# A change to a kernel

A Trainium2 kernel in raw Bass. Each change is traced through the code before it is run; then its result is given, and at the end why.

## The inputs

From the reference program:

~~~python
D_MODEL = 2048
BATCH = 1
SEQ = 256
DEPTH = 2
N_MIXERS = 2
NORM_EPS = 1e-6
ATT_HEADS = 16
ATT_HEAD_DIM = D_MODEL // ATT_HEADS
ATT_WIDTH = ATT_HEADS * ATT_HEAD_DIM
MOBA_BLOCK = 256
MOBA_TOPK = 3
MOBA_QCHUNK = 16
ROPE_THETA = 10000.0
MLSTM_HEADS = 8
MLSTM_V_WIDTH = 2 * D_MODEL
MLSTM_V_DIM = MLSTM_V_WIDTH // MLSTM_HEADS
MLSTM_QK_DIM = MLSTM_V_DIM // 2
MLSTM_QK_WIDTH = MLSTM_HEADS * MLSTM_QK_DIM
MLSTM_CONV = 4
MLSTM_CHUNK = 64
MLSTM_IN_WIDTH = 2 * MLSTM_QK_WIDTH + 3 * MLSTM_V_WIDTH + 2 * MLSTM_HEADS
kernel_name = "hybrid_moba_mlstm_adaln"
_drawn_inputs = setup_inputs
def setup_inputs(seed: int = 0) -> dict:
    key = jax.random.key(seed)
    ks = jax.random.split(key, 16)
    d = D_MODEL
    n_att = (DEPTH + 1) // 2
    n_ml = DEPTH // 2
    nrm = jax.random.normal
    x = nrm(ks[0], (BATCH, SEQ, d), jnp.float32)
    c = nrm(ks[1], (BATCH, d), jnp.float32)
    norm_w = 1.0 + 0.02 * nrm(ks[2], (DEPTH, d), jnp.float32)
    ada_w = nrm(ks[3], (DEPTH, d, 3 * d), jnp.float32) * d ** -0.5
    ada_b = 0.02 * nrm(ks[4], (DEPTH, 3 * d), jnp.float32)
    att_w_in = nrm(ks[5], (n_att, d, 4 * ATT_WIDTH), jnp.float32) * d ** -0.5
    att_q_norm = 1.0 + 0.02 * nrm(ks[6], (n_att, ATT_HEAD_DIM), jnp.float32)
    att_k_norm = 1.0 + 0.02 * nrm(ks[7], (n_att, ATT_HEAD_DIM), jnp.float32)
    att_w_out = nrm(ks[8], (n_att, ATT_WIDTH, d), jnp.float32) * ATT_WIDTH ** -0.5
    mlstm_w_in = nrm(ks[9], (n_ml, d, MLSTM_IN_WIDTH), jnp.float32) * d ** -0.5
    i_bias = 0.1 * nrm(ks[10], (n_ml, MLSTM_HEADS), jnp.float32)
    f_bias = 3.0 + 3.0 * jax.random.uniform(ks[11], (n_ml, MLSTM_HEADS), jnp.float32)
    mlstm_gate_b = jnp.concatenate([i_bias, f_bias], axis=-1)
    mlstm_conv_w = nrm(ks[12], (n_ml, MLSTM_CONV, 2 * MLSTM_QK_WIDTH), jnp.float32) * MLSTM_CONV ** -0.5
    mlstm_norm_w = 1.0 + 0.02 * nrm(ks[13], (n_ml, MLSTM_V_WIDTH), jnp.float32)
    mlstm_w_out = nrm(ks[14], (n_ml, MLSTM_V_WIDTH, d), jnp.float32) * MLSTM_V_WIDTH ** -0.5
    return {"x": x, "c": c, "norm_w": norm_w, "ada_w": ada_w, "ada_b": ada_b,
            "att_w_in": att_w_in, "att_q_norm": att_q_norm, "att_k_norm": att_k_norm,
            "att_w_out": att_w_out, "mlstm_w_in": mlstm_w_in, "mlstm_gate_b": mlstm_gate_b,
            "mlstm_conv_w": mlstm_conv_w, "mlstm_norm_w": mlstm_norm_w, "mlstm_w_out": mlstm_w_out}
def setup_inputs(seed=0):
    import zlib
    import numpy as np
    out = dict(_drawn_inputs(seed))
    spreads = {}
    factors = {'norm_w': 6.063, 'att_q_norm': 8.0, 'att_k_norm': 8.0, 'mlstm_norm_w': 8.0}
    for name, (base, spread) in spreads.items():
        noise = np.random.default_rng([zlib.crc32(name.encode()), seed]).standard_normal(out[name].shape)
        drawn = base * np.exp(spread * noise) if base else spread * noise
        out[name] = __import__('jax').numpy.asarray(drawn.astype(out[name].dtype))
    for name, factor in factors.items():
        out[name] = (out[name] * factor).astype(out[name].dtype)
    return out
~~~

## The kernel

This version passes the check below. Parts that the changes do not touch are left out, as marked.

~~~python
from contextlib import ExitStack
import concourse.bass as bass
from concourse import mybir
ALU = mybir.AluOpType
ACT = mybir.ActivationFunctionType
AX = mybir.AxisListType
F32 = mybir.dt.float32
F32R = mybir.dt.float32r
BF16 = mybir.dt.bfloat16
P = 128
D = 2048
SEQ = 256
NT = SEQ // P
KT = D // P
EPS = 1e-6
H0, HD = 16, 128
G0 = 4
# ... lines 18 to 25 left out
NC = 512
KG = 2
UNIT = KT // KG
BODY = 5 * UNIT
HEAD = 4 * UNIT
LEAD = 5
ADA_SLOTS = 4
CHUNKS = D // NC
Q_, K_, V_, Z_, O_ = range(5)
# ... lines 35 to 46 left out
START = sum(len(b) for b in BLOCKS0)
GROUP0 = [0, START, START + 3 * UNIT, START + 7 * UNIT]
LAST0 = GROUP0[G0 - 1] + BODY
# ... lines 50 to 56 left out
NG0 = len(ORDER0)
# ... lines 58 to 60 left out
GATE_STEP, F_ROW = 24, 64
# ... lines 62 to 65 left out
def build(nc, x, c, norm_w, ada_w, ada_b, att_w_in, att_q_norm, att_k_norm, att_w_out,
# ... lines 67 to 76 left out
    with ctx:
# ... lines 78 to 82 left out
        h_hi = sb("h_hi", [P, KT, SEQ], F32R)
# ... lines 84 to 86 left out
        stream = sb("stream", [P, NT, D])
        ada_raw = sb("ada_raw", [P, ADA_SLOTS, 2, NC])
# ... lines 89 to 91 left out
        scale_c = sb("scale_c", [P, 2, KT])
        shift_c = sb("shift_c", [P, 2, KT])
# ... lines 94 to 117 left out
        xn = part(0, 4096, "p (t n) -> p t n", t=NT)
# ... lines 119 to 124 left out
        h_full = part(4096, 1024, "p (b n) -> p b n", b=2)
# ... lines 126 to 130 left out
        v0 = part(5120, 1024, "p (t n) -> p t n", t=NT)
        p0 = part(7168, 1536, "p (h n) -> p h n", h=HG)
        dump0 = part(7168, 1024, "p (t h d) -> p t h d", t=NT, h=HG)
        y0 = part(8704, 1024, "p (t n) -> p t n", t=NT)
# ... lines 135 to 140 left out
        xnT = stream[:].rearrange("p t n -> p (t n)").rearrange("p (k s) -> p k s", s=SEQ)
# ... lines 142 to 161 left out
        xsq = stat[:, 0:8].rearrange("p (t c) -> p t c", t=NT)
# ... lines 163 to 190 left out
        def sem(name):
            return ctx.enter_context(nc.semaphore(name))
        consts_in, rows_in, norms_in, gates_in = (sem(n) for n in (
            "consts_in", "rows_in", "norms_in", "gates_in"))
        x_in, x_again, ones_set, rows_turned = (sem(n) for n in (
            "x_in", "x_again", "ones_set", "rows_turned"))
        cond_ready, rows_out, masks_ready, rope_table = (sem(n) for n in (
            "cond_ready", "rows_out", "masks_ready", "rope_table"))
        pad_zeroed, half_set, hi_ready, lo_ready = (sem(n) for n in (
            "pad_zeroed", "half_set", "hi_ready", "lo_ready"))
        granule_used, ada_tile, ada_bias_in, ada_summed = (sem(n) for n in (
            "granule_used", "ada_tile", "ada_bias_in", "ada_summed"))
        gate_out, mod_out, bias_zeroed, in_evac = (sem(n) for n in (
            "gate_out", "mod_out", "bias_zeroed", "in_evac"))
        out_part, out_evac, xsq_ready, xss_ready = (sem(n) for n in (
            "out_part", "out_evac", "xsq_ready", "xss_ready"))
        xrs_step, xn_act, xn_dve, ht_done = (sem(n) for n in (
            "xrs_step", "xn_act", "xn_dve", "ht_done"))
        h_act, h_ready, rope_part, rope_done = (sem(n) for n in (
            "h_act", "h_ready", "rope_part", "rope_done"))
        qk_rs_step, qkt_done, qkT_ready, s0_done = (sem(n) for n in (
            "qk_rs_step", "qkt_done", "qkT_ready", "s0_done"))
        max_step, p0_ready, inv0_ready, pt0_done = (sem(n) for n in (
            "max_step", "p0_ready", "inv0_ready", "pt0_done"))
        pT0_ready, pv0_done, y_done, yt_done = (sem(n) for n in (
            "pT0_ready", "pv0_done", "y_done", "yt_done"))
        y_hi_ready, y_lo_ready, gate_hi_ready, gate_lo_ready = (sem(n) for n in (
            "y_hi_ready", "y_lo_ready", "gate_hi_ready", "gate_lo_ready"))
        gates_done, g_step, g_act, gate_zeroed = (sem(n) for n in (
            "gates_done", "g_step", "g_act", "gate_zeroed"))
        row_step, a_stored, a_in, bc_masked = (sem(n) for n in (
            "row_step", "a_stored", "a_in", "bc_masked"))
        m_done, mask_step = (sem(n) for n in ("m_done", "mask_step"))
        neg_m_ready, floor_ready, conv_step, qk1_ready = (sem(n) for n in (
            "neg_m_ready", "floor_ready", "conv_step", "qk1_ready"))
        s1_done, d1_ready, p1_ready, den_step = (sem(n) for n in (
            "s1_done", "d1_ready", "p1_ready", "den_step"))
        pt1_done, pT1_ready, pv1_done, sq1_ready = (sem(n) for n in (
            "pt1_done", "pT1_ready", "pv1_done", "sq1_ready"))
        coef_step, y_part, x1_step, x1_chunk = (sem(n) for n in (
# ... lines 231 to 238 stand in the diff
        ada_in = [ctx.enter_context(nc.semaphore(f"ada_in{i}")) for i in range(ADA_SLOTS)]
        def wait(eng, sem, value):
            if not isinstance(value, int) or value > 0:
                eng.wait_ge(sem, value)
        def number(it, c):
            return it * BODY + c
        def fills(it, c):
            return it * (BODY // LEAD) + (c // LEAD + 1)
        MOD, GATE = 0, 1
        ADA_LATE = 4 * KT
# ... lines 249 to 255 stand in the diff
                  (3, 55, z_added, 4))
        SUM_GATE0 = [(129, 3), (130, 2), (148, 3), (149, 2)]
        def takes0():
            at = {}
            spans = ((-LEAD, 14, KT), (9, 2, 5), (11, 10, 11), (21, 2, 5), (23, 13, 11), (40, 105, 6 * KT))
            n = KT
            for first, places, count in spans:
                for a in range(count):
                    at.setdefault(first + a * places // count, []).append(n)
                    n += 1
            return at
        TAKES0 = takes0()
        def ada_at(count, span):
            at = {}
# ... lines 270 to 279 stand in the diff
            elif g == 0 and u < V_:
                a = u
            elif g == 0 and u == V_:
                return mixes[0]
            elif in_parts(u, g):
                if r < 6 and not (g == 1 and u == Z_ and r >= 4) or (u, g) == (Z_, 0):
                    return mixes[1]
                a = (u, g) == (Z_, 2)
            else:
                a = u + (g < 3)
            return both[a % 2]
        def load_raw(sp, it, c, src, tiles=KG):
            wait(sp, lo_ready, number(it, c) - LEAD + 1)
            sp.dma_start(raw[:, c % LEAD, :].rearrange("p (t n) -> p t n", t=tiles), src
                         ).then_inc(raw_in[c % LEAD], 16)
# ... lines 295 to 310 left out
        def load_ada(sp, n):
            if n < ADA_GATE0:
                kind, layer, b = MOD, n // ADA_LATE, n % ADA_LATE // KT
            else:
                kind, layer, b = GATE, (n - ADA_GATE0) // (2 * KT), (n - ADA_GATE0) // KT % 2
            cols = [slice(0, 2), slice(b * NC, (b + 1) * NC)] if kind == MOD else \
                [slice(2, 3), slice(b * 2 * NC, (b + 1) * 2 * NC)]
            if n % KT == 0:
                wait(sp, ada_tile, n - KT + 1)
                bias = ada_bias[0:1] if kind == MOD else ada_bias[0:1].rearrange("p s n -> p (s n)")
# ... lines 321 to 325 left out
            sp.dma_start(dst, ada[layer][:, n % KT, cols[0], cols[1]]).then_inc(ada_in[n % ADA_SLOTS], 16)
        def sp_group1(sp, it, at={}):
            for i in range(BODY):
                if i < HEAD:
                    load_in1(sp, it + 1, it, NG0 + HEAD + i, i)
                else:
                    load_out(sp, w_out1, it, it, NG0 + HEAD + i, i - HEAD)
                for a in at.get(i - LEAD, []):
                    load_ada(sp, ADA_GATE1 + KT + a)
        def sp_program(sp):
# ... lines 336 to 338 left out
            sp.dma_start(stream[:], x_v).then_inc(x_in, 16)
# ... lines 340 to 349 left out
            for i in range(-LEAD, NG0 - LEAD):
# ... lines 351 to 353 left out
                if i == START:
                    for j, row in enumerate((0, F_ROW)):
                        sp.dma_start(gate_b[row:row + H1, :],
                                     mlstm_gate_b[0, j * H1:(j + 1) * H1].rearrange("(h o) -> h o", o=1)
                                     ).then_inc(gates_in, 16)
                    sp.dma_start(gate_w[:], w_in1[:, :, 2 * QK1 + 3 * VW1:]).then_inc(gates_in, 16)
            sp.wait_ge(ada_tile, ADA_GATE1)
            for q in range(CHUNKS):
# ... lines 362 to 372 stand in the diff
            base = NG0 + HEAD + (H1 - 1) * BODY
            for q in range(UNIT):
                load_out(sp, w_out1, H1 - 1, 0, base + q, q)
            for q in range(CHUNKS):
                sp.wait_ge(out_evac, 2 + CHUNKS * (G0 + H1 - 1) + q + 1)
                sp.dma_start(out_v[:, :, q * NC:(q + 1) * NC], stream[:, :, q * NC:(q + 1) * NC]
                             ).then_inc(stored, 16)
            sp.wait_ge(stored, 16 * CHUNKS)
        def hi(act, it, c):
            act.wait_ge(raw_in[c % LEAD], fills(it, c) * 16)
            wait(act, granule_used, number(it, c) - LEAD + 1)
            act.activation(w_hi[:, c % LEAD, :], raw[:, c % LEAD, :], ACT.Copy).then_inc(hi_ready, 1)
        def norm_act(act, layer):
            for q in range(CHUNKS):
                if layer == 0:
# ... lines 388 to 394 stand in the diff
            for q in range(CHUNKS):
                if layer == 1 and q > 1:
                    h_make(act, 1, 2 * (q - 2))
                    h_make(act, 1, 2 * (q - 2) + 1)
                act.activation(xn[:, 0, q * NC:(q + 1) * NC], stream[:, 0, q * NC:(q + 1) * NC],
                               ACT.Copy, scale=xrs[:, 0:1]).then_inc(xn_act, 1)
        def turn_bank(layer, q):
            return mix[q % 4] if layer or q < 4 else proj[q // 2 % 2][q % 2]
        def xnT_evac(act, q):
            act.wait_ge(ht_done, q + 1)
            act.activation(xnT[:, 2 * q:2 * q + 2, :].rearrange("p k s -> p (k s)"), turn_bank(0, q)[:], ACT.Copy
                           ).then_inc(xnT_act, 1)
        def mod_evac0(act, b):
            act.wait_ge(ada_summed, b + 1)
            act.activation(shift_c[:, 0, 4 * b:4 * b + 4], mix[3][:, 0:4], ACT.Copy)
            act.wait_ge(norm_out, 1)
            for kt in range(4 * b, 4 * b + 4):
                op = act.activation(scale_c[:, 0, kt:kt + 1], mix[3][:, 4 + kt % 4:5 + kt % 4], ACT.Identity,
                                    scale=norm_c[:, kt:kt + 1], bias=norm_c[:, kt:kt + 1])
            op.then_inc(mod_out, 1)
        def h_make(act, layer, q):
# ... lines 416 to 431 stand in the diff
        def z_copy(act, j, c):
            act.wait_ge(granule_used, c + 1)
            act.activation(parts[j], mixes[1][:], ACT.Copy).then_inc(z_copied, 1)
        def z_silu(act):
            for g in range(G0 - 1):
                act.wait_ge(z_added, 6 + g)
                act.activation(z0[g], z0[g], ACT.Silu).then_inc(z_ready, 1)
# ... lines 439 to 441 left out
        def qk_evac(act, g, u, c):
            act.wait_ge(granule_used, c + 1)
# ... lines 444 to 452 left out
        def vz_evac(act, g, u, c, dst, func=ACT.Copy):
            act.wait_ge(granule_used, c + 1)
            act.activation(dst, pair0(u, g, UNIT - 1)[:], func).then_inc(in_evac, 1)
        def copy_evac(act, u, end, dst, func=ACT.Copy):
            act.wait_ge(granule_used, end)
            act.activation(dst, both[u % 2][:], func).then_inc(in_evac, 1)
        def qkT_evac(act, g):
            act.wait_ge(qkt_done, g + 1)
            for i in range(2):
                op = act.activation(qkT[:, 2 * i:2 * i + 2].rearrange("p h s t -> p h (s t)"), mixes[i][:], ACT.Copy)
            op.then_inc(qkT_ready, 1)
        def exp0(act, g):
            act.wait_ge(max_step, 2 * g + 2)
            for h in range(HG):
                for t in range(NT):
                    a, b = (0, P) if t == 0 else (P, 3 * P)
                    i = t * HG + h
                    op = act.activation(p0[:, h, a:b], mix[h][:, a:b], ACT.Exp, scale=q_scale[:, i:i + 1],
                                        bias=neg_max[:, i:i + 1], accum_out=row_sum[:, i:i + 1])
            op.then_inc(p0_ready, 1)
        def pT0_evac(act, g):
            act.wait_ge(pt0_done, g + 1)
            for i in range(2):
                op = act.activation(pT0[:, 2 * i:2 * i + 2, :], mixes[i][:, :, 0:3 * P], ACT.Copy)
            op.then_inc(pT0_ready, 1)
        def y_hi_act(act, n, scales=None, y_hi=y_hi[:]):
            act.wait_ge(yt_done, n + 1)
            if scales is None:
                op = act.activation(y_hi.rearrange("p (a f) s -> p a (f s)", a=2), mixes[1][:], ACT.Copy)
            else:
                for f in range(4):
                    op = act.activation(y_hi[:, f, :], mix[2 + f // 2][:, (f % 2) * SEQ:(f % 2 + 1) * SEQ], ACT.Copy,
                                        scale=vnorm_c[:, bass.ds(scales * 4 + f, 1)])
            op.then_inc(y_hi_ready, 1)
# ... lines 487 to 498 left out
        def decay1(act, h):
# ... lines 500 to 502 left out
            for t in range(NT):
                a, b = (0, P) if t == 0 else (P, 3 * P)
                op = act.activation(decay[:, a:b], a_bc_flat[:, bass.ds(h * 384 + a, b - a)], ACT.Exp,
                                    bias=neg_m_flat[:, bass.ds(h + t * H1, 1)])
# ... lines 507 to 526 left out
        def run(eng, prepare, it, base, n, tasks, start=0):
            for i in range(start, n):
                prepare(eng, it, base + i + LEAD)
                for task in tasks.get(i, []):
                    task()
# ... lines 532 to 537 left out
        def gate_tasks(fn, places, b0):
            return {p: [lambda j=j, bank=bank: fn(bank, b0 + j)] for j, (p, bank) in enumerate(places)}
        def act_program(act):
            act.wait_ge(consts_in, 16)
            act.activation(mask_b[:], const[:, C_MASK:C_MASK + P], ACT.Copy)
            act.activation(ident_b[:], ident, ACT.Copy).then_inc(masks_ready, 1)
# ... lines 544 to 550 stand in the diff
                {i: [lambda b=b: mod_evac0(act, b), lambda b=b: h_make(act, 0, 2 * b), lambda b=b: h_make(act, 0, 2 * b + 1)]
                 for i, b in SUM_AFTER.items()},
                {i: [lambda j=j, i=i: z_copy(act, j, i)] for j, i in Z_COPIES},
                {41: [lambda: q_evac(act, 0, 41)], 43: [lambda: qk_evac(act, 0, 1, 43)],
                 45: [lambda: vz_evac(act, 0, V_, 45, v0)], 51: [lambda: qkT_evac(act, 0)],
                 54: [lambda: exp0(act, 0)], 58: [lambda: pT0_evac(act, 0)], 60: [lambda: z_silu(act)],
# ... lines 557 to 567 stand in the diff
            run(act, hi, 0, 0, NG0, layer0, -LEAD)
            norm_act(act, 1)
            for q in range(4, UNIT):
                h_make(act, 1, q)
            run(act, hi, 0, NG0, HEAD, merged(
                {5: [lambda: gates_evac(act), lambda: gates_log(act)], 6: [lambda: a_store(act)],
                 7: [lambda: a_spread(act)], 10: [lambda: floor_exp(act)]},
                act_group1(act, 0, 0, NG0),
# ... lines 576 to 588 left out
        def lo(dve, it, c):
            dve.wait_ge(hi_ready, number(it, c) + 1)
            dve.tensor_tensor(w_lo[:, c % LEAD, :], raw[:, c % LEAD, :], w_hi[:, c % LEAD, :].bitcast(F32),
                              ALU.subtract).then_inc(lo_ready, 1)
        def take_ada(dve, n):
# ... lines 594 to 599 left out
            else:
                if n >= ADA_GATE1:
                    dve.wait_ge(gate_summed, 2 * ((n - ADA_GATE1) // KT + 1))
# ... lines 603 to 606 left out
            dve.scalar_tensor_tensor(out=sum_, in0=w, scalar=cond[:, t:t + 1], in1=other,
                                     op0=ALU.mult, op1=ALU.add).then_inc(ada_tile, 1)
        def mod_evac(dve, bank, k, layer, b):
            dve.wait_ge(ada_summed, k + 1)
            at = slice(b * 4 + layer * KT, b * 4 + layer * KT + 4)
# ... lines 612 to 627 stand in the diff
            for q in range(CHUNKS):
                if layer == 1 and q > 1:
                    h_rest(dve, 1, 2 * (q - 2))
                    h_rest(dve, 1, 2 * (q - 2) + 1)
                dve.tensor_scalar(xn[:, 1, q * NC:(q + 1) * NC], stream[:, 1, q * NC:(q + 1) * NC],
# ... lines 633 to 638 stand in the diff
        def rope_tables(dve):
            dve.wait_ge(norms_in, 48)
            half = HD // 2
            for i in range(2):
                for t in range(NT):
                    dve.tensor_tensor(rope_a[:, i, t, :], trig[:, 0, t, :], qk_norm[:, i, :], ALU.mult)
                    dve.tensor_tensor(rope_b[:, i, t, 0:half], trig[:, 1, t, 0:half], qk_norm[:, i, half:HD], ALU.mult)
                    op = dve.tensor_tensor(rope_b[:, i, t, half:HD], trig[:, 1, t, half:HD], qk_norm[:, i, 0:half],
                                           ALU.mult)
            op.then_inc(rope_table, 1)
        def rope(dve, g, u):
# ... lines 650 to 654 left out
            src, dst = qk_in[:, u], rot[:, u]
# ... lines 656 to 674 left out
        def max0(dve, g):
            dve.wait_ge(s0_done, g + 1)
            for h in range(HG):
                for t in range(NT):
                    a, b = (0, P) if t == 0 else (P, 3 * P)
                    dve.reduce_max(row_max[:, t * HG + h:t * HG + h + 1], mix[h][:, a:b], AX.X)
            dve.tensor_scalar(q_scale, qk_rs[:, 0:8], SCALE0, None, ALU.mult).then_inc(max_step, 1)
            dve.wait_ge(max_step, 2 * g + 1)
            dve.scalar_tensor_tensor(out=neg_max, in0=row_max, scalar=-1.0, in1=q_scale,
                                     op0=ALU.mult, op1=ALU.mult).then_inc(max_step, 1)
        def inv0(dve, g):
            dve.wait_ge(p0_ready, g + 1)
            dve.reciprocal(inv_sum, row_sum).then_inc(inv0_ready, 1)
        def y0_out(dve, g):
# ... lines 689 to 692 left out
            else:
                dve.wait_ge(z_ready, g + 1)
# ... lines 695 to 702 left out
        def y_lo_dve(dve, n, scales=None, y_hi=y_hi[:], y_lo=y_lo[:]):
            dve.wait_ge(y_hi_ready, n + 1)
            if scales is None:
                halves = "p (a f) s -> p a (f s)"
                op = dve.tensor_tensor(y_lo.rearrange(halves, a=2), mixes[1][:],
                                       y_hi.rearrange(halves, a=2).bitcast(F32), ALU.subtract)
            else:
                for f in range(4):
                    src = mix[2 + f // 2][:, (f % 2) * SEQ:(f % 2 + 1) * SEQ]
                    op = dve.scalar_tensor_tensor(out=y_lo[:, f, :], in0=src, scalar=vnorm_c[:, bass.ds(scales * 4 + f, 1)],
                                                  in1=y_hi[:, f, :].bitcast(F32), op0=ALU.mult, op1=ALU.subtract)
            op.then_inc(y_lo_ready, 1)
        def gate_both(q):
            return gate[:, q * NC:(q + 1) * NC].rearrange("p (o n) -> p o n", o=1).to_broadcast([P, NT, NC])
        def out_evac0(dve, o, q, c):
            dve.wait_ge(granule_used, c + 1)
            dve.wait_ge(out_evac, o * CHUNKS + (q + 2))
            x_q = stream[:, :, q * NC:(q + 1) * NC]
            dve.tensor_tensor(x_q, pair0(O_, o, 2 * q)[:], x_q, ALU.add).then_inc(out_evac, 1)
        def out_evac1(dve, o, q, end):
            dve.wait_ge(granule_used, end)
            dve.wait_ge(out_evac, o * CHUNKS + (q + 2))
            dve.tensor_tensor(scaled, both[q % 2][:], gate_both(q), ALU.mult).then_inc(out_part, 1)
# ... lines 726 to 737 stand in the diff
            for j in range(4):
                w = conv_flat[:, bass.ds(h * (2 * TAPS) + ((j // 2) * (QK1 // P) + j % 2) * TAPS + tap, 1)]
                src = qk_pad[:, j, tap:tap + SEQ]
                if tap == 0:
                    op = dve.tensor_scalar(cv[:, j, :], src, w, None, ALU.mult)
                else:
                    dve.wait_ge(conv_step, h * 16 + (4 * tap + j - 3))
                    op = dve.scalar_tensor_tensor(out=cv[:, j, :], in0=src, scalar=w, in1=cv[:, j, :],
# ... lines 746 to 779 left out
        def gate_part(g, i):
            first = i * F_ROW
# ... lines 782 to 814 left out
        def floor_exp(act):
            act.wait_ge(m_done, 1)
            act.activation(neg_m_flat, mix[2][:, 0:16], ACT.Copy, scale=-1.0).then_inc(neg_m_ready, 1)
            act.activation(floor_m[:].rearrange("p t h -> p (t h)"), mix[2][:, 16:32], ACT.Exp, scale=-1.0
                           ).then_inc(floor_ready, 1)
        def gates_a(dve):
            dve.wait_ge(g_act, 1)
            dve.scalar_tensor_tensor(out=e_row, in0=f_row, scalar=-1.0, in1=f_row, op0=ALU.mult, op1=ALU.min
                                     ).then_inc(g_step, 1)
        def gates_rows(dve):
            dve.wait_ge(g_act, 3)
            dve.scalar_tensor_tensor(out=log_f, in0=f_row, scalar=0.0, in1=e_row, op0=ALU.min, op1=ALU.subtract
                                     ).then_inc(row_step, 1)
            dve.wait_ge(row_step, 1)
            dve.tensor_tensor_scan(out=cum_f, data0=log_f, data1=log_f, initial=0.0, op0=ALU.add, op1=ALU.min
                                   ).then_inc(row_step, 1)
            dve.wait_ge(row_step, 2)
            dve.tensor_tensor(a_row, i_row, cum_f, ALU.subtract).then_inc(row_step, 1)
            dve.wait_ge(row_step, 3)
            dve.tensor_tensor_scan(out=m_row, data0=a_row, data1=a_row, initial=0.0, op0=ALU.max, op1=ALU.max
                                   ).then_inc(row_step, 1)
            dve.wait_ge(row_step, 4)
            dve.tensor_tensor(m_tot, cum_f, m_row, ALU.add).then_inc(row_step, 1)
        def bc_mask(dve):
            dve.wait_ge(a_in, 16)
            below = const[:, C_MASK:C_MASK + P].rearrange("p (o n) -> p o n", o=1).to_broadcast([P, H1, P])
            dve.tensor_tensor(a_bc[:, :, 0:P], a_bc[:, :, P:2 * P], below, ALU.add)
            dve.tensor_tensor(a_bc[:, :, 2 * P:3 * P], a_bc[:, :, 2 * P:3 * P], below, ALU.add).then_inc(bc_masked, 1)
# ... lines 843 to 845 left out
        def dve_program(dve):
            dve.wait_ge(norm_turned, 1)
            dve.tensor_copy(norm_c[:], proj[0][0][:, 32:64]).then_inc(norm_out, 1)
            dve.wait_ge(cond_ready, 1)
            for n in range(KT):
                take_ada(dve, n)
                if n == 1:
# ... lines 853 to 906 stand in the diff
            it = H1 - 2
            run(dve, lo, it, NG0 + HEAD, BODY, merged(
                {1: [lambda: y_lo_dve(dve, it + G0, it)],
                 34: [lambda: y_lo_dve(dve, G0 + H1 - 1, H1 - 1, y_hi_last, y_lo_last)]},
                dve_group1(dve, it + 1, 32), evacs1(it)))
            base = NG0 + HEAD + (H1 - 1) * BODY
            for i in range(UNIT):
# ... lines 914 to 917 left out
        def gpsimd_program(pool):
# ... lines 919 to 927 left out
            def norm_power(layer):
                pool.wait_ge(xss_ready, layer + 1)
                pool.tensor_scalar(xrs, xss, 1.0 / D, EPS, ALU.mult, ALU.add).then_inc(xrs_step, 1)
                pool.wait_ge(xrs_step, 2 * layer + 1)
                pool.tensor_tensor(xrs, xrs, neg_half[:, 0:2], ALU.pow).then_inc(xrs_step, 1)
            norm_power(0)
            pool.wait_ge(h_act, KT)
            pool.memset(stream[:, 0, :], 0.0)
            pool.memset(stream[:, 1, :], 0.0).then_inc(out_evac, 2)
            pool.wait_ge(out_evac, 2)
            pool.sem_inc(stream_zeroed, 1)
            for g in range(G0):
                pool.wait_ge(in_evac, in0(g, 1))
                pool.tensor_tensor(qk_rs, qk_ss, per_hd[:], ALU.mult).then_inc(qk_rs_step, 1)
                pool.wait_ge(qk_rs_step, 3 * g + 1)
                pool.tensor_tensor(qk_rs, qk_rs, eps_c[:], ALU.add).then_inc(qk_rs_step, 1)
# ... lines 944 to 968 left out
        def granule0(pe, c):
# ... lines 970 to 972 left out
            if in_parts(u, g):
                first, last = ORDER0[c - 1][:2] != (u, g), ORDER0[c + 1][:2] != (u, g)
            else:
                first, last = r == 0, r == UNIT - 1
            for k in range(KG):
                kt = KG * r + k
# ... lines 979 to 1008 left out
        def granule_in(pe, it, c, u, r, banks=None):
            pe.wait_ge(lo_ready, number(it, c) + 1)
            for k in range(KG):
                kt = KG * r + k
# ... lines 1013 to 1017 left out
        def granule_qk1(pe, it, c, r):
            pe.wait_ge(lo_ready, number(it, c) + 1)
            for k in range(2 * KG):
                kt = 2 * KG * (r % 4) + k
# ... lines 1022 to 1026 left out
            op.then_inc(granule_used, 1)
        def granule_out(pe, o, it, c, q, n=None, y_hi=y_hi, y_lo=y_lo, ps=None):
            j = q // 2
            pe.wait_ge(lo_ready, number(it, c) + 1)
            if q == 0:
                pe.wait_ge(y_lo_ready, o + 1)
            if ps is None:
                ps = both[j % 2]
                if q % 2 == 0:
                    if j < 2 and n is not None:
                        pe.wait_ge(in_evac, n - 1 + j)
                    else:
                        pe.wait_ge(out_evac, o * CHUNKS + (j + 1))
# ... lines 1040 to 1044 left out
            op.then_inc(granule_used, 1)
# ... lines 1046 to 1054 left out
                                  ident[0:TAPS, 0:TAPS])
            op.then_inc(conv_turned, 1)
        def turn_x(pe, layer, q):
            pe.wait_ge(xn_act, CHUNKS * layer + q // 2 + 1)
# ... lines 1059 to 1064 stand in the diff
                    op = pe.transpose(turn_bank(layer, q)[:, k * SEQ + t * P:k * SEQ + (t + 1) * P],
                                      xn[:, t, kt * P:(kt + 1) * P], ident)
            op.then_inc(ht_done, 1)
        def mod_sum(pe, bank, k, which):
# ... lines 1069 to 1073 left out
        def gate_sum(pe, bank, b):
            first = (ADA_GATE0 if b < CHUNKS else ADA_GATE1) // KT
            pe.wait_ge(ada_tile, (first + b % CHUNKS // 2 + 1) * KT)
            op = pe.matmul(mix[bank][:], ones[:], ada_acc[:, b // 2 % 2, b % 2, :], start=True, stop=True)
            op.then_inc(gate_summed, 1)
        def turn_qk0(pe, g, free, count):
            pe.wait_ge(rope_done, 2 * g + 2)
            wait(pe, y_lo_ready, g)
            pe.wait_ge(free, count)
            if g == 0:
                pe.wait_ge(in_evac, in0(0, V_))
            for h in range(HG):
                for u in range(2):
                    for t in range(NT):
                        op = pe.transpose(mix[h][:, (u * NT + t) * P:(u * NT + t + 1) * P], rot[:, u, t, h, :], ident)
            op.then_inc(qkt_done, 1)
        def masked(pe, bank):
            return pe.matmul(bank, ident_b[:], mask_b[:], start=False, stop=True)
        def scores0(pe, g):
            pe.wait_ge(qkT_ready, g + 1)
            for h in range(HG):
                q, k = qkT[:, h, 0, :], qkT[:, h, 1, :]
                pe.matmul(mix[h][:, 0:P], q[:, 0:P], k[:, 0:P], start=True, stop=False)
                masked(pe, mix[h][:, 0:P])
                pe.matmul(mix[h][:, P:3 * P], q[:, P:SEQ], k, start=True, stop=False, skip_group_check=True)
                op = pe.matmul(mix[h][:, 2 * P:3 * P], ident_b[:], mask_b[:], start=False, stop=True,
                               skip_group_check=True)
            op.then_inc(s0_done, 1)
        def turn_p0(pe, g):
            pe.wait_ge(p0_ready, g + 1)
            for h in range(HG):
                for i in range(3):
                    op = pe.transpose(mix[h][:, i * P:(i + 1) * P], p0[:, h, i * P:(i + 1) * P], ident)
            op.then_inc(pt0_done, 1)
        def pv0(pe, g):
            pe.wait_ge(pT0_ready, g + 1)
            if g == 1:
                pe.wait_ge(z_added, 9)
            else:
                pe.wait_ge(in_evac, in0(g, V_))
            v = v_of[g]
            for h in range(HG):
                d = slice(h * HD, (h + 1) * HD)
                pe.matmul(mix[0][:, d], pT0[:, h, 0:P], v[:, 0, d], start=True, stop=True)
                pe.matmul(mix[1][:, d], pT0[:, h, P:2 * P], v[:, 0, d], start=True, stop=False)
                op = pe.matmul(mix[1][:, d], pT0[:, h, 2 * P:3 * P], v[:, 1, d], start=False, stop=True)
            op.then_inc(pv0_done, 1)
        def turn_y(pe, n, y, mods=None):
            if mods is not None:
                pe.wait_ge(mod_out, mods)
            pe.wait_ge(y_done, n + 1)
            for f in range(4):
                for t in range(NT):
                    op = pe.transpose(mix[2 + f // 2][:, (f % 2) * SEQ + t * P:(f % 2) * SEQ + (t + 1) * P],
                                      y[:, t, f * P:(f + 1) * P], ident)
            op.then_inc(yt_done, 1)
# ... lines 1130 to 1163 left out
        def pv1(pe, h):
            pe.wait_ge(pT1_ready, h + 1)
            pe.wait_ge(in_evac, 4 * h + (IN0 + 2))
            pe.wait_ge(y_lo_ready, h + G0)
# ... lines 1168 to 1172 left out
        def pe_segment(pe, it, base, group, o, tasks, out_too, before=None):
# ... lines 1174 to 1187 left out
        def pe_program(pe):
            turn_rows(pe)
            pe.wait_ge(ones_set, 1)
            pe.wait_ge(rows_out, 1)
            pe.wait_ge(masks_ready, 1)
            pe.wait_ge(cond_ready, 1)
            pe.wait_ge(xn_act, CHUNKS)
# ... lines 1195 to 1216 stand in the diff
                claim0(pe, i)
                u, g, r = ORDER0[i]
                if u == O_:
                    last = {"y_hi": y_hi_last, "y_lo": y_lo_last} if g == G0 - 1 else {}
                    granule_out(pe, g, 0, i, r, ps=pair0(u, g, r), **last)
# ... lines 1222 to 1225 left out
            pe.wait_ge(gate_out, CHUNKS)
            def rest_of_h(i):
                for q in {1: [4, 5], 2: [6, 7]}.get(i, []):
                    turn_x(pe, 1, q)
                pe.wait_ge(h_ready, UNIT + min(UNIT, 2 * (i + 1)))
# ... lines 1231 to 1242 left out
            pe.wait_ge(gate_out, 2 * CHUNKS)
# ... lines 1244 to 1300 left out
~~~

## The check

Each version is built for the chip and then run in the instruction-level simulator with its race detector on. The run must end, and the outputs must be finite and agree with the reference within bounds. A version can fail by a data race, a semaphore race, a deadlock, NaN or inf, wrong values, a read of memory that it has not written, or a refusal by the build. The simulator fills memory that was never written with NaN and refuses most reads of bytes that still belong to an earlier tile. The race detector takes semaphore waits and drains, with what follows from them, as order. Queue order serves between TensorE's matmuls and transposes, except in the row-tile case below; on another engine it does not order a compute instruction's write after an earlier compute instruction's read, whatever the distance. It also counts as data races, when nothing orders them, two engines on one PSUM bank and 32-partition quadrant, reads included; two matmuls from different row tiles of one tiling mode into one bank and quadrant; and two Pool instructions in which different Q7 cores both read or both write the same 16 partitions, the cores being counted from each operand's start partition. A wait on an engine's compute instruction covers its earlier compute instructions. Most reads of SBUF or PSUM bytes last written under another tensor's name are refused, padding included.

## Change 1, to the kernel above

~~~diff
--- before.py
+++ after.py
@@ -231,8 +231,8 @@
             "coef_step", "y_part", "x1_step", "x1_chunk"))
         stored, stream_zeroed, gate_summed = (sem(n) for n in (
             "stored", "stream_zeroed", "gate_summed"))
-        xnT_act, xnT_dve, z_copied, z_added, z_ready = (sem(n) for n in (
-            "xnT_act", "xnT_dve", "z_copied", "z_added", "z_ready"))
+        xnT_act, z_copied, z_added, z_ready, xsq_dve, h_full_ready, x1_sum = (sem(n) for n in (
+            "xnT_act", "z_copied", "z_added", "z_ready", "xsq_dve", "h_full_ready", "x1_sum"))
         c_in, conv_turned, norm_turned = (sem(n) for n in ("c_in", "conv_turned", "norm_turned"))
         norm_out = sem("norm_out")
         raw_in = [ctx.enter_context(nc.semaphore(f"raw_in{i}")) for i in range(LEAD)]
@@ -249,7 +249,7 @@
         ADA_GATE0 = ADA_LATE + 4 * KT
         ADA_GATE1 = ADA_GATE0 + 2 * KT
         SUM_AFTER = {10: 1, 21: 2, 36: 3}
-        SUM_MOD1 = {70: 4, 86: 5, 96: 6, 110: 7}
+        SUM_MOD1 = {70: 4, 88: 5, 97: 6, 110: 7}
         Z_COPIES = ((0, 3), (1, 6), (2, 9), (3, 13))
         Z_ADDS = ((0, 17, z_copied, 1), (1, 20, z_copied, 2), (2, 27, z_copied, 3), (3, 32, z_copied, 4),
                   (0, 35, z_added, 1), (0, 47, z_added, 5), (1, 51, z_added, 2), (2, 53, z_added, 3),
@@ -270,10 +270,12 @@
             for a in range(count):
                 at.setdefault(a * span // count, []).append(a)
             return at
-        AT_GATE1 = ada_at(KT, 27)
+        AT_GATE1 = [{12 + a: [a] for a in range(KT)}, ada_at(KT, 25)]
         SUM_GATE1 = [(28, 0), (29, 1)]
         def in0(g, u):
             return (0, 3, 5, 8)[g] + u + 1
+        def late0(g):
+            return 2 if g == 1 else 0
         def pair0(u, g, r):
             if u == O_:
                 a = r // 2 + (g == 0)
@@ -362,11 +364,11 @@
                 sp.dma_start(ada_raw[:, q], x_v[:, :, q * NC:(q + 1) * NC]).then_inc(x_again, 16)
             for i in range(HEAD):
                 load_in1(sp, 0, 0, NG0 + i, i)
-                for a in AT_GATE1.get(i - LEAD, []):
+                for a in AT_GATE1[0].get(i - LEAD, []):
                     if a == 0:
                         sp.wait_ge(x1_chunk, CHUNKS)
                     load_ada(sp, ADA_GATE1 + a)
-            sp_group1(sp, 0, AT_GATE1)
+            sp_group1(sp, 0, AT_GATE1[1])
             with sp.Fori(1, H1 - 2) as it:
                 sp_group1(sp, it)
             sp_group1(sp, H1 - 2)
@@ -388,7 +390,7 @@
                     act.wait_ge(x_in, 16)
                 else:
                     act.wait_ge(x1_chunk, q + 1)
-                for t in range(NT):
+                for t in range(1 if layer and q == CHUNKS - 1 else NT):
                     act.activation(xn[:, t, q * NC:(q + 1) * NC], stream[:, t, q * NC:(q + 1) * NC],
                                    ACT.Square, accum_out=xsq[:, t, q:q + 1]).then_inc(xsq_ready, 1)
             act.wait_ge(xrs_step, 2 * (layer + 1))
@@ -416,16 +418,17 @@
             act.wait_ge(mod_out, q // 2 + 1 if layer == 0 else 2 * CHUNKS)
             if layer:
                 act.wait_ge(ht_done, UNIT + q + 1)
-            elif q < 4:
+            else:
                 act.wait_ge(xnT_act, q + 1)
-            else:
-                act.wait_ge(xnT_dve, q - 3)
             wait(act, h_ready, UNIT * layer + q - 1)
             for k in range(2):
                 kt = 2 * q + k
                 src = turn_bank(layer, q)[:, k * SEQ:(k + 1) * SEQ] if layer else xnT[:, kt, :]
-                act.activation(h_hi[:, kt, :], src, ACT.Identity, scale=scale_c[:, layer, kt:kt + 1],
-                               bias=shift_c[:, layer, kt:kt + 1])
+                op = act.activation(h_hi[:, kt, :], src, ACT.Identity, scale=scale_c[:, layer, kt:kt + 1],
+                                    bias=shift_c[:, layer, kt:kt + 1])
+                if layer and q % 2:
+                    op.then_inc(h_act, 1)
+                    continue
                 act.activation(h_full[:, q % 2, k * SEQ:(k + 1) * SEQ], src, ACT.Identity,
                                scale=scale_c[:, layer, kt:kt + 1],
                                bias=shift_c[:, layer, kt:kt + 1]).then_inc(h_act, 1)
@@ -544,7 +547,7 @@
             act.wait_ge(rows_turned, 1)
             act.activation(cond[:], proj[1][0][:, 0:KT], ACT.Silu).then_inc(cond_ready, 1)
             norm_act(act, 0)
-            for q in range(4):
+            for q in range(UNIT):
                 xnT_evac(act, q)
             layer0 = merged(
                 {-4: [lambda: mod_evac0(act, 0), lambda: h_make(act, 0, 0)], -3: [lambda: h_make(act, 0, 1)]},
@@ -557,11 +560,11 @@
                  65: [lambda: y_hi_act(act, 0)], 68: [lambda: gates_hi(act)]},
                 *[{GROUP0[g] + 7: [lambda g=g: q_evac(act, g, GROUP0[g] + 7)],
                    GROUP0[g] + 15: [lambda g=g: qk_evac(act, g, 1, GROUP0[g] + 15)],
-                   GROUP0[g] + 20: [lambda g=g: qkT_evac(act, g)],
-                   GROUP0[g] + 23: ([] if g == 1 else [lambda g=g: vz_evac(act, g, V_, GROUP0[g] + 23, v0)])
+                   GROUP0[g] + late0(g) + 20: [lambda g=g: qkT_evac(act, g)],
+                   GROUP0[g] + late0(g) + 23: ([] if g == 1 else [lambda g=g: vz_evac(act, g, V_, GROUP0[g] + 23, v0)])
                    + [lambda g=g: exp0(act, g)],
-                   GROUP0[g] + 27: [lambda g=g: pT0_evac(act, g)]} for g in range(1, G0)],
-                {GROUP0[1] + 34: [lambda: y_hi_act(act, 1)], GROUP0[2] + 34: [lambda: y_hi_act(act, 2)],
+                   GROUP0[g] + late0(g) + 27: [lambda g=g: pT0_evac(act, g)]} for g in range(1, G0)],
+                {GROUP0[1] + 36: [lambda: y_hi_act(act, 1)], GROUP0[2] + 34: [lambda: y_hi_act(act, 2)],
                  GROUP0[3] + 31: [lambda: vz_evac(act, 3, Z_, GROUP0[3] + 31, z0[3], ACT.Silu)],
                  GROUP0[3] + 34: [lambda: y_hi_act(act, 3, None, y_hi_last)]},
                 gate_tasks(lambda bank, b: gate_evac(act, bank, b), SUM_GATE0, 0))
@@ -612,16 +615,14 @@
             dve.tensor_copy(shift_flat[:, at], mix[bank][:, 0:4])
             dve.scalar_tensor_tensor(out=scale_flat[:, at], in0=mix[bank][:, 4:8], scalar=1.0, in1=norm_c[:, at],
                                      op0=ALU.add, op1=ALU.mult).then_inc(mod_out, 1)
-        def xnT_copy(dve, q):
-            dve.wait_ge(ht_done, q + 1)
-            dve.tensor_copy(xnT[:, 2 * q:2 * q + 2, :].rearrange("p k s -> p (k s)"), turn_bank(0, q)[:]
-                            ).then_inc(xnT_dve, 1)
         def z_add(dve, j, c, sem_, value):
             dve.wait_ge(granule_used, c + 1)
             dve.wait_ge(sem_, value)
             dve.tensor_tensor(parts[j], pair0(*ORDER0[c])[:], parts[j], ALU.add).then_inc(z_added, 1)
         def norm_sum(dve, layer):
-            dve.wait_ge(xsq_ready, NT * CHUNKS * (layer + 1))
+            dve.wait_ge(xsq_ready, NT * CHUNKS * (layer + 1) - layer)
+            if layer:
+                dve.wait_ge(xsq_dve, 1)
             dve.tensor_reduce(xss, xsq, AX.X, ALU.add).then_inc(xss_ready, 1)
         def norm_scale(dve, layer):
             dve.wait_ge(xrs_step, 2 * (layer + 1))
@@ -633,6 +634,14 @@
                                   xrs[:, 1:2], None, ALU.mult).then_inc(xn_dve, 1)
         def h_rest(dve, layer, q):
             dve.wait_ge(h_act, KT * layer + 2 * (q + 1))
+            if layer and q % 2:
+                for k in range(2):
+                    kt = 2 * q + k
+                    op = dve.tensor_scalar(h_full[:, 1, k * SEQ:(k + 1) * SEQ],
+                                           turn_bank(1, q)[:, k * SEQ:(k + 1) * SEQ],
+                                           scale_c[:, 1, kt:kt + 1], shift_c[:, 1, kt:kt + 1], ALU.mult, ALU.add)
+                op.then_inc(h_full_ready, 1)
+                dve.wait_ge(h_full_ready, q // 2 + 1)
             dve.tensor_tensor(h_lo[:, 2 * q:2 * q + 2, :].rearrange("p k t -> p (k t)"), h_full[:, q % 2, :],
                               h_hi[:, 2 * q:2 * q + 2, :].rearrange("p k t -> p (k t)").bitcast(F32),
                               ALU.subtract).then_inc(h_ready, 1)
@@ -726,12 +735,28 @@
             dve.wait_ge(out_part, (o - G0) * CHUNKS + (q + 1))
             x_q = stream[:, :, q * NC:(q + 1) * NC]
             dve.tensor_tensor(x_q, scaled, x_q, ALU.add).then_inc(out_evac, 1)
-        def layer0_end(dve, q):
-            dve.wait_ge(out_evac, 2 + CHUNKS * (G0 - 1) + q + 1)
+        def x1_base(dve, q):
+            dve.wait_ge(out_evac, 2 + CHUNKS * (G0 - 2) + q + 1)
+            dve.wait_ge(gate_out, q + 1)
+            dve.wait_ge(x_again, 16 * (q + 1))
             x_q = stream[:, :, q * NC:(q + 1) * NC]
             dve.tensor_tensor(x_q, x_q, gate_both(q), ALU.mult).then_inc(x1_step, 1)
             dve.wait_ge(x1_step, q + 1)
-            dve.tensor_tensor(x_q, x_q, ada_raw[:, q], ALU.add).then_inc(x1_chunk, 1)
+            dve.tensor_tensor(x_q, x_q, ada_raw[:, q], ALU.add).then_inc(x1_sum, 1)
+        def layer0_end(dve, q, c):
+            dve.wait_ge(granule_used, c + 1)
+            dve.wait_ge(x1_sum, q + 1)
+            last = ada_raw[:, q]
+            dve.tensor_tensor(last, pair0(O_, G0 - 1, 2 * q)[:], gate_both(q), ALU.mult).then_inc(out_evac, 1)
+            dve.wait_ge(out_evac, 2 + CHUNKS * (G0 - 1) + q + 1)
+            x_q = stream[:, :, q * NC:(q + 1) * NC]
+            dve.tensor_tensor(x_q, last, x_q, ALU.add).then_inc(x1_chunk, 1)
+        def square_last(dve):
+            q = CHUNKS - 1
+            dve.wait_ge(x1_chunk, CHUNKS)
+            x_t = stream[:, 1, q * NC:(q + 1) * NC]
+            dve.scalar_tensor_tensor(out=xn[:, 1, q * NC:(q + 1) * NC], in0=x_t, scalar=1.0, in1=x_t,
+                                     op0=ALU.mult, op1=ALU.mult, accum_out=xsq[:, 1, q:q + 1]).then_inc(xsq_dve, 1)
         def conv(dve, h, tap):
             if tap == 0:
                 dve.wait_ge(in_evac, 4 * h + (IN0 + 1))
@@ -853,54 +878,55 @@
                     dve.wait_ge(conv_turned, 1)
                     dve.tensor_copy(vnorm_c[:], proj[0][1][:, 128:160])
                     dve.tensor_copy(conv_flat, proj[0][1][:, 0:P]).then_inc(rows_out, 1)
-                if n == 13:
-                    rope_tables(dve)
-                    dve.wait_ge(rope_table, 1)
                 if n == 3:
                     norm_sum(dve, 0)
                 if n == 5:
                     norm_scale(dve, 0)
-                if n == 9:
-                    for q in range(4, UNIT):
-                        xnT_copy(dve, q)
             outs = [GROUP0[g + 1] - UNIT for g in (1, 2)] + [LAST0 - UNIT]
             layer0 = merged(
                 {i: [lambda args=args: z_add(dve, *args)] for args in Z_ADDS for i in args[1:2]},
                 {-3: [lambda: h_rest(dve, 0, 0)], -2: [lambda: h_rest(dve, 0, 1)]},
                 *[{i + 1: [lambda b=b: h_rest(dve, 0, 2 * b)], i + 2: [lambda b=b: h_rest(dve, 0, 2 * b + 1)]}
                   for i, b in SUM_AFTER.items()],
-                {42: [lambda: rope(dve, 0, 0)], 45: [lambda: rope(dve, 0, 1)], 53: [lambda: max0(dve, 0)],
+                {38: [lambda: rope_tables(dve), lambda: dve.wait_ge(rope_table, 1)], 42: [lambda: rope(dve, 0, 0)], 45: [lambda: rope(dve, 0, 1)], 53: [lambda: max0(dve, 0)],
                  56: [lambda: inv0(dve, 0)], 63: [lambda: y0_out(dve, 0)], 65: [lambda: y_lo_dve(dve, 0)],
                  69: [lambda: gates_lo(dve)], 72: [lambda: dve.wait_ge(stream_zeroed, 1)]},
-                *[{GROUP0[g] + 8: [lambda g=g: rope(dve, g, 0)], GROUP0[g] + 16: [lambda g=g: rope(dve, g, 1)],
-                   GROUP0[g] + 22: [lambda g=g: max0(dve, g)], GROUP0[g] + 25: [lambda g=g: inv0(dve, g)],
-                   GROUP0[g] + 32: [lambda g=g: y0_out(dve, g)]} for g in range(1, G0)],
-                {GROUP0[1] + 34: [lambda: y_lo_dve(dve, 1)], GROUP0[2] + 34: [lambda: y_lo_dve(dve, 2)],
+                {first + 2 * q + 1: [lambda o=o, q=q, first=first: out_evac0(dve, o, q, first + 2 * q + 1)]
+                 for o, first in enumerate(outs) for q in range(CHUNKS)},
+                *[{GROUP0[g] + 8: [lambda g=g: rope(dve, g, 0)],
+                   GROUP0[g] + 16 + late0(g) // 2: [lambda g=g: rope(dve, g, 1)],
+                   GROUP0[g] + late0(g) + 22: [lambda g=g: max0(dve, g)],
+                   GROUP0[g] + late0(g) + 25: [lambda g=g: inv0(dve, g)],
+                   GROUP0[g] + late0(g) + 32: [lambda g=g: y0_out(dve, g)]} for g in range(1, G0)],
+                {GROUP0[1] + 36: [lambda: y_lo_dve(dve, 1)], GROUP0[2] + 34: [lambda: y_lo_dve(dve, 2)],
                  GROUP0[3] + 34: [lambda: y_lo_dve(dve, 3, None, y_hi_last, y_lo_last)]},
-                *[{first + 2 * q + 1: [lambda o=o, q=q, first=first: out_evac0(dve, o, q, first + 2 * q + 1)]
-                   for q in range(CHUNKS)} for o, first in enumerate(outs)],
                 {i + 1: [lambda k=k: mod_evac(dve, 3, k, 1, k - 4)] for i, k in SUM_MOD1.items()},
                 {i: [lambda n=n: take_ada(dve, n) for n in ns] for i, ns in TAKES0.items()},
-                {LAST0 - 1: [lambda: dve.wait_ge(gate_out, CHUNKS), lambda: dve.wait_ge(x_again, 16 * CHUNKS)]},
-                {LAST0 + 2 * q + 1: [lambda q=q: out_evac0(dve, G0 - 1, q, LAST0 + 2 * q + 1),
-                                     lambda q=q: layer0_end(dve, q)] for q in range(CHUNKS)})
-            run(dve, lo, 0, 0, NG0, layer0, -LEAD)
+                {i: [lambda q=q: x1_base(dve, q)] for q, i in enumerate((150, 151, 152, 154))})
+            run(dve, lo, 0, 0, NG0 - LEAD, layer0, -LEAD)
+            for q in range(1, CHUNKS):
+                layer0_end(dve, q - 1, LAST0 + 2 * q - 1)
+                lo(dve, 0, NG0 + q - 1)
+            layer0_end(dve, CHUNKS - 1, NG0 - 1)
+            square_last(dve)
             norm_sum(dve, 1)
+            lo(dve, 0, NG0 + CHUNKS - 1)
             norm_scale(dve, 1)
+            lo(dve, 0, NG0 + CHUNKS)
             for q in range(4, UNIT):
                 h_rest(dve, 1, q)
             dve.wait_ge(pad_zeroed, 1)
             run(dve, lo, 0, NG0, HEAD, merged(
-                {5: [lambda: gates_a(dve)], 6: [lambda: gates_rows(dve)], 9: [lambda: bc_mask(dve)]},
+                {5: [lambda: gates_a(dve)], 6: [lambda: gates_rows(dve)], 12: [lambda: bc_mask(dve)]},
                 dve_group1(dve, 0, 31),
-                {i: [lambda a=a: take_ada(dve, ADA_GATE1 + a) for a in g] for i, g in AT_GATE1.items()}))
+                {i: [lambda a=a: take_ada(dve, ADA_GATE1 + a) for a in g] for i, g in AT_GATE1[0].items()}))
             def evacs1(it):
                 return {HEAD + 2 * q + 1: [lambda q=q: out_evac1(dve, it + G0, q, number(it, NG0 + HEAD + HEAD + 2 * q + 2))]
                         for q in range(CHUNKS)}
             run(dve, lo, 0, NG0 + HEAD, BODY, merged(
                 {1: [lambda: y_lo_dve(dve, G0, 0)], HEAD: [lambda: dve.wait_ge(gate_out, 2 * CHUNKS)]},
                 dve_group1(dve, 1, 32), evacs1(0),
-                {i: [lambda a=a: take_ada(dve, ADA_GATE1 + KT + a) for a in g] for i, g in AT_GATE1.items()}))
+                {i: [lambda a=a: take_ada(dve, ADA_GATE1 + KT + a) for a in g] for i, g in AT_GATE1[1].items()}))
             with dve.Fori(1, H1 - 2) as it:
                 run(dve, lo, it, NG0 + HEAD, BODY, merged(
                     {1: [lambda: y_lo_dve(dve, it + G0, it)]}, dve_group1(dve, it + 1, 32), evacs1(it)))
@@ -1059,6 +1085,8 @@
             pe.wait_ge(xn_dve, CHUNKS * layer + q // 2 + 1)
             if layer and q >= 4:
                 pe.wait_ge(h_act, KT + 2 * (q - 3))
+                if q % 2:
+                    pe.wait_ge(h_full_ready, (q - 4) // 2 + 1)
             for k in range(2):
                 for t in range(NT):
                     kt = 2 * q + k
@@ -1195,22 +1223,22 @@
             pe.wait_ge(xn_dve, CHUNKS)
             for q in range(UNIT):
                 turn_x(pe, 0, q)
-            pe.wait_ge(xnT_act, 4)
+            pe.wait_ge(xnT_act, UNIT)
             mod_sum(pe, 3, 0, 0)
-            pe.wait_ge(xnT_dve, 4)
             free = [(y_lo_ready, G0 - 1)] * 2 + [(y_lo_ready, G0)] * 2
-            sum_free = {10: (z_copied, 3), 21: (z_added, 2), 36: (z_added, 5), 70: (y_lo_ready, 1), 86: (pT0_ready, 2),
-                        96: (y_lo_ready, 2), 110: (pT0_ready, 3)}
+            sum_free = {10: (z_copied, 3), 21: (z_added, 2), 36: (z_added, 5), 70: (y_lo_ready, 1), 88: (pT0_ready, 2),
+                        97: (y_lo_ready, 2), 110: (pT0_ready, 3)}
             layer0 = merged(
                 {i: [lambda i=i, k=k: sum_behind(pe, *sum_free[i], mod_sum, 3, k, k % 2)]
                  for i, k in (SUM_AFTER | SUM_MOD1).items()},
                 {51: [lambda: turn_qk0(pe, 0, z_added, 6)], 53: [lambda: scores0(pe, 0)],
                  58: [lambda: turn_p0(pe, 0)], 62: [lambda: pv0(pe, 0)], 65: [lambda: turn_y(pe, 0, y0)]},
-                *[{GROUP0[g] + 20: [lambda g=g, free_=free_: turn_qk0(pe, g, *free_)],
-                   GROUP0[g] + 22: [lambda g=g: scores0(pe, g)],
-                   GROUP0[g] + 27: [lambda g=g: turn_p0(pe, g)], GROUP0[g] + 31: [lambda g=g: pv0(pe, g)]}
+                *[{GROUP0[g] + late0(g) + 20: [lambda g=g, free_=free_: turn_qk0(pe, g, *free_)],
+                   GROUP0[g] + late0(g) + 22: [lambda g=g: scores0(pe, g)],
+                   GROUP0[g] + late0(g) + 27: [lambda g=g: turn_p0(pe, g)],
+                   GROUP0[g] + late0(g) + 31: [lambda g=g: pv0(pe, g)]}
                   for g, free_ in ((1, (mod_out, 5)), (2, (mod_out, 7)), (3, (gate_out, 2)))],
-                {GROUP0[1] + 34: [lambda: turn_y(pe, 1, y0, 6)], GROUP0[2] + 34: [lambda: turn_y(pe, 2, y0, 8)],
+                {GROUP0[1] + 36: [lambda: turn_y(pe, 1, y0, 6)], GROUP0[2] + 34: [lambda: turn_y(pe, 2, y0, 8)],
                  GROUP0[3] + 34: [lambda: turn_y(pe, 3, y0)]},
                 gate_tasks(lambda bank, b: sum_behind(pe, *free[b], gate_sum, bank, b), SUM_GATE0, 0))
             for i in range(NG0):
~~~

### Trace

**1. The hunks in order.**
- Semaphores: `xnT_dve` goes; `xsq_dve`, `h_full_ready` and `x1_sum` arrive.
- `SUM_MOD1` keys 86 and 96 become 88 and 97.
- `AT_GATE1` becomes a pair, `{12 + a: [a] ...}` and `ada_at(KT, 25)`. `late0` is added.
- SP: the HEAD loop uses `AT_GATE1[0]`, `sp_group1` uses `AT_GATE1[1]`. Both fill `ada_raw` slots and raise `ada_in`.
- `norm_act`: one Square fewer in layer 1.
- `h_make`: in layer 0 waits on `xnT_act` for every q; skips `h_full` for odd q in layer 1.
- ACT evacuates all 8 `xnT` tiles. Group 1 attention tasks move two places.
- DVE: `xnT_copy` is removed, `norm_sum` gets new counts, `h_rest` builds `h_full[:, 1]`.
- `layer0_end` is split into `x1_base` and `layer0_end`; `square_last` is new.
- DVE program: `rope_tables` moves to 38, the layer 0 tail is unrolled, `bc_mask` moves to 12, the gate takes are rescheduled.
- PE: `turn_x` gets a wait on `h_full_ready`; `xnT_act` is awaited to 8; places move to match.

**2. Constants.** KT = 2048/128 = 16, UNIT = 8, HEAD = 32, BODY = 40, LEAD = 5. `in0` gives 3, 2 and 3 evacuations in groups 0, 1 and 2, and V of group 1 and Z of groups 0 to 2 pass through parts. That suggests START = 56, GROUP0 = [0, 56, 80, 112], LAST0 = 152 and NG0 = 160. BLOCKS0 is left out, so these four are inferred; ADA_GATE1 = 64 + 64 + 32 = 160 is printed arithmetic.

**3. xnT on ACT.** Is every `xnT` tile written before use? `for q in range(UNIT): xnT_evac(act, q)` waits for `ht_done` q+1 and raises `xnT_act` to 8. `h_make` waits for q+1, and PE waits for 8 before `mod_sum`. The tiles overwrite `stream`, but PE waits for `xn_dve` at CHUNKS before the turns, so DVE's reads of x are over. Closed by the `ht_done` wait.

**4. Layer 1 h.** For q=1, `h_make` raises `h_act` twice (k=0, 1). `h_rest` waits for 16 + 4 = 20, reads the bank, raises `h_full_ready` to 1 and waits for 1. For q=3, 5, 7 the values are 2, 3, 4, matching `q // 2 + 1`. PE's turn at q=5 reuses mix[1] and waits for `h_full_ready` 1; q=7 reuses mix[3] and waits for 2. ACT's bank reads precede DVE's through `h_act`. `tensor_scalar` with a PSUM input and SBUF output is legal, with one tensor input. No bank conflict here.

**5. x1_base.** At q=0 it needs `out_evac` 2 + 8 + 1 = 11, the value that `out_evac0(2, 0)` produces at place 145; q=3 needs 14, produced at 151, while x1_base(3) stands at 154. `x_again` is issued once SP has loaded granule 159, which needs `lo_ready` 155. DVE has passed that by place 150. SP also awaits `ada_tile` 160: TAKES0 spans hold 16+5+11+5+11+96 = 144 takes after the first 16, and the last stands at 40 + 95*105//96 = 143. `gate_out` 4 comes from the sum at 149. No cycle.

**6. layer0_end and the unrolled tail.** The run to 155 reaches lo(159). Then come end(0), lo(160), end(1), lo(161), end(2), lo(162), end(3), square, lo(163), lo(164). The next run starts at lo(165), so no granule is lost. lo(161) needs hi(161), hence granule 156, whose bank is released by `out_evac` 15 from end(0); that precedes it. `last` overwrites `ada_raw[:, q]` after `x1_sum`, and the product is awaited through `out_evac` before it is read. SP refills `ada_raw` only after `x1_chunk` 4. Closed by `sp.wait_ge(x1_chunk, CHUNKS)`.

**7. Squares.** ACT gives 8 + 7 = 15, and `norm_sum` awaits 16 - 1 = 15 plus `xsq_dve` 1. `square_last` waits for `x1_chunk` 4. The later overwrite of `xn[:, 1]` follows `xrs_step` 4, which follows the sum. The accumulation is over 512 products in fp32; the Trainium skill does not say which operation `accum_out` folds with here. The printed names ask for a sum.

**8. Gate ada loads in the HEAD.** Are all 16 tiles of `AT_GATE1[0]` loaded? Its keys are 12 + 0 = 12 up to 12 + 15 = 27. SP walks `for i in range(HEAD)` and takes `AT_GATE1[0].get(i - LEAD, [])`.
- First trip: i=0, key -5, nothing.
- i=17: key 12, a=0, waits for `x1_chunk`, loads n=160.
- i=24: key 19, a=7, loads n=167.
- Last trip: i=31, key 26, a=14, loads n=174.

Key 27 would need i=32, outside the range. The old dictionary ended at 15*27//16 = 25, inside. Might the following call cover it? `sp_group1(sp, 0, AT_GATE1[1])` receives the other dictionary, and issues `load_ada(sp, ADA_GATE1 + KT + a)`, n ≥ 176. The tile n=175 is therefore never loaded.

**9. What DVE does.** The HEAD run has i = 0..31 and includes key 27: `take_ada(dve, ADA_GATE1 + a)` with n = 175, slot 175 % 4 = 3. The wait inside `take_ada` is left out; the increment is printed as `ada_in[n % ADA_SLOTS], 16`. Loads into slot 3 so far are n = 3, 7, ..., 171, which is 43 loads and 688. The take of tile 175 is the 44th of this slot and needs 704.

Can a later load supply it? The next for slot 3 is n=179, a=3, at key 3*25//16 = 4, hence `sp_group1` i=9. That trip first loads granule 192 + 9 = 201, which waits for `lo_ready` 201 - 5 + 1 = 197. DVE at place 27 has just issued lo(160+27+5) = lo(192), so `lo_ready` stands at 193. SP passes granule 197 (needs 193) at i=5 and stops at granule 198, which needs 194. DVE will not issue lo(193) until the take ends. The load of n=179 cannot be reached, whatever its slot wait says.

**10. Does everyone then stop?** ACT needs `raw_in` for granule 198 at the latest. PE needs `lo_ready` 194 for granule 193. DVE waits for `ada_in[3]` 704. SP waits for `lo_ready` 194. No other printed line raises either semaphore, so the ring does not open.

**11. Remaining places.** Group 1 moves together on all engines: turn at 76+2, scores at 78+2, evacuation and `turn_y` at +36. `SUM_MOD1` 88 follows pT0 at 85 and its DVE task at 89 precedes `turn_y` at 92 with mods 6. `rope_tables` at 38 is awaited there before rope at 42. `bc_mask` at 12 only comes later. The gate keys of the second group, 0 to 23, lie within BODY for both SP and DVE. Nothing earlier fails on the printed lines.

**12. Forecast.** The certain fault is the missing load of ada tile 175, from key 27 against an SP loop that ends at key 26. It should stop DVE at place 27 of the layer 1 head and, through `lo_ready`, SP, ACT and PE. The residual doubt is `take_ada`'s unprinted wait and hidden aliases in the parts. A deadlock is expected.

Verdict before the run: it deadlocks (chance of passing: 4 in 100).

### Result

The version failed with a semaphore race.

~~~text
SemaphoreRace: DVE (I-4109) waits for semaphore $105 x_again >= 16, which can be met by SP (I-716) (incremented it to 16) and also by SP (I-719) (incremented it to 64): on hardware the wait may pass after either.
~~~

## Trying a fix

DVE's wait is `dve.wait_ge(x_again, 16 * (q + 1))` in `x1_base` at q=0. SP issues four loads, each adding 16 to `x_again`, with no wait between them: I-716 is the first, and I-719, reported with the full 64, the fourth. Nothing orders the later increments after this wait or after the first load's, and the DMAs may finish in any order, so 16 does not name chunk 0; 32 and 48 have the same slip. The changed wait set it off: the old code awaited `16 * CHUNKS`. A repair can count all four; SP issues them unconditionally, so awaiting 64 needs no new semaphore. Separately, step 8 holds: key 27 of `AT_GATE1[0]` lies past SP's last key, 26, so its 16 consecutive keys must start at 11 at the latest.

~~~diff
--- before.py
+++ after.py
@@ -271,5 +271,5 @@
                 at.setdefault(a * span // count, []).append(a)
             return at
-        AT_GATE1 = [{12 + a: [a] for a in range(KT)}, ada_at(KT, 25)]
+        AT_GATE1 = [{11 + a: [a] for a in range(KT)}, ada_at(KT, 25)]
         SUM_GATE1 = [(28, 0), (29, 1)]
         def in0(g, u):
@@ -739,5 +739,5 @@
             dve.wait_ge(out_evac, 2 + CHUNKS * (G0 - 2) + q + 1)
             dve.wait_ge(gate_out, q + 1)
-            dve.wait_ge(x_again, 16 * (q + 1))
+            dve.wait_ge(x_again, 16 * CHUNKS)
             x_q = stream[:, :, q * NC:(q + 1) * NC]
             dve.tensor_tensor(x_q, x_q, gate_both(q), ALU.mult).then_inc(x1_step, 1)
~~~

A wait for 64 leaves no uncounted increment. SP issues all four loads after granule 159 without needing `x1_base`, so the larger count should open no cycle. Keys 11 to 26 fit SP's head loop, and both engines use the same dictionary, so tile 175 is loaded before its take. The remaining risks are the fold of `accum_out` in `square_last`, left-out slot waits, and a race that the first report hid. A pass is likely. Chance of passing: 80 in 100.

The patched version passed the check.

The patched version, which was not run on a chip, passed, so the report is gone and no further fault shows. Awaiting 64 cures the race; `x1_base(0)` to `x1_base(2)` give up starting before all four loads land. The key hunk closes a gap plain from the printed lines, but no run tested it alone. Granule 159, as the last one before these loads, rests on the trace's inferred `NG0`.

## Why change 1 failed

The rule for DMA increments on one semaphore is that one which a wait did not count is safe only when it is ordered after the wait or after the increments that the wait counted. The message applies it to `x_again`. Before the change, one wait for `16 * CHUNKS` at `LAST0 - 1` counted all four increments.

The second fault has its own rule: a load and its take must both lie within the ranges that their engines walk, which for SP end `LEAD` places earlier. The old dictionary ended at key 25 and met it.

A chip could be harmed by the race too. The Trainium skill's DMA page says that a DMA's engines finish independently, that a later DMA's early +1s can fill the count, and that stale data was observed on trn2 in a test that shared a semaphore this way. Here q=0 could add bytes of x that had not arrived. This kernel was not run on a chip.

The trace in hindsight. Step 5 went wrong. It treated `x_again` only as a question of whether the wait could be reached ("`x_again` is issued once SP has loaded granule 159") and closed with "No cycle". It never quoted `dve.wait_ge(x_again, 16 * (q + 1))`, and it did not ask whether 16 means that the first load has finished. Step 11's "Nothing earlier fails on the printed lines" is false for the same reason: `x1_base(0)` stands at place 150, before the layer 1 head.

Step 12 and the verdict forecast a deadlock, but the check reported a semaphore race. The deadlock of steps 8 to 10 is a separate fault, which the message does not report. Step 8's arithmetic holds: n = 175 is not loaded. That DVE then stalls is likely but not certain, since the wait in `take_ada` is left out. No run shows that stall. The patched version does not have the gap, because its last key is 11 + 15 = 26.

To carry over. When a wait counts only some of the DMA increments on a semaphore, check that each increment it leaves out is ordered after the wait or after the increments that it counts; if one is not, the count does not show which DMA has landed.
